# A change to a kernel

A Trainium2 kernel in raw Bass. Each change is traced through the code before it is run; then its result is given, and at the end why.

## The inputs

From the reference program:

~~~python
D_MODEL = 1024
BATCH = 1
SEQ = 512
DEPTH = 2
N_MIXERS = 2
D_FF = 2816
NORM_EPS = 1e-6
CHUNK = 64
HG_DK = 128
HG_HEADS = D_MODEL // HG_DK
HG_DV = D_MODEL // HG_HEADS
HG_IN = 4 * D_MODEL
N_HG_LAYERS = (DEPTH + 1) // 2
GD_QK_HEADS = 8
GD_V_HEADS = 16
GD_DK = 128
GD_DV = 128
GD_KEY = GD_QK_HEADS * GD_DK
GD_VAL = GD_V_HEADS * GD_DV
GD_QKV = 2 * GD_KEY + GD_VAL
GD_CONV = 4
GD_IN = GD_QKV + GD_VAL + 2 * GD_V_HEADS
N_GD_LAYERS = DEPTH // 2
kernel_name = "hgrn2_gdn_macaron_sandwich_trunk"
_drawn_inputs = setup_inputs
def setup_inputs(seed: int = 0) -> dict:
    key = jax.random.key(seed)
    ks = jax.random.split(key, 16)
    def nrm(k, shape, scale):
        return jax.random.normal(k, shape, jnp.float32) * scale
    dt = jnp.exp(jax.random.uniform(ks[13], (N_GD_LAYERS, GD_V_HEADS), jnp.float32,
                                    minval=math.log(1e-3), maxval=math.log(1e-1)))
    return {
        "x": nrm(ks[0], (BATCH, SEQ, D_MODEL), 1.0),
        "norm_gains": 1.0 + nrm(ks[1], (DEPTH, 6, D_MODEL), 0.02),
        "ffn1_w_in": nrm(ks[2], (DEPTH, D_MODEL, 2 * D_FF), D_MODEL ** -0.5),
        "ffn1_w_out": nrm(ks[3], (DEPTH, D_FF, D_MODEL), D_FF ** -0.5),
        "ffn2_w_in": nrm(ks[4], (DEPTH, D_MODEL, 2 * D_FF), D_MODEL ** -0.5),
        "ffn2_w_out": nrm(ks[5], (DEPTH, D_FF, D_MODEL), D_FF ** -0.5),
        "hg_w_in": nrm(ks[6], (N_HG_LAYERS, D_MODEL, HG_IN), D_MODEL ** -0.5),
        "hg_lower_bounds": 1.0 + nrm(ks[7], (N_HG_LAYERS, HG_HEADS * HG_DK), 0.1),
        "hg_norm_gain": 1.0 + nrm(ks[8], (N_HG_LAYERS, HG_DV), 0.02),
        "hg_w_out": nrm(ks[9], (N_HG_LAYERS, HG_HEADS * HG_DV, D_MODEL), D_MODEL ** -0.5),
        "gd_w_in": nrm(ks[10], (N_GD_LAYERS, D_MODEL, GD_IN), D_MODEL ** -0.5),
        "gd_conv_w": nrm(ks[11], (N_GD_LAYERS, GD_CONV, GD_QKV), GD_CONV ** -0.5),
        "gd_a_log": jnp.log(jax.random.uniform(ks[12], (N_GD_LAYERS, GD_V_HEADS), jnp.float32,
                                                minval=1.0, maxval=16.0)),
        "gd_dt_bias": dt + jnp.log(-jnp.expm1(-dt)),
        "gd_norm_gain": 1.0 + nrm(ks[14], (N_GD_LAYERS, GD_DV), 0.02),
        "gd_w_out": nrm(ks[15], (N_GD_LAYERS, GD_VAL, D_MODEL), GD_VAL ** -0.5),
    }
def setup_inputs(seed=0):
    import zlib
    import numpy as np
    out = dict(_drawn_inputs(seed))
    spreads = {}
    factors = {}
    for name, (base, spread) in spreads.items():
        noise = np.random.default_rng([zlib.crc32(name.encode()), seed]).standard_normal(out[name].shape)
        drawn = base * np.exp(spread * noise) if base else spread * noise
        out[name] = __import__('jax').numpy.asarray(drawn.astype(out[name].dtype))
    for name, factor in factors.items():
        out[name] = (out[name] * factor).astype(out[name].dtype)
    return out
~~~

## The kernel

This version passes the check below. Parts that the changes do not touch are left out, as marked.

~~~python
import concourse.bass as bass
from concourse import mybir
from contextlib import ExitStack
P = 128
TOK = 512
D = 1024
KD = D // P
FF = 2816
KF = FF // P
# ... lines 10 to 15 stand in the diff
GROUPS = 8
VH = 16
TAPS = 4
# ... lines 19 to 21 left out
TILES = 2 * NT
# ... lines 23 to 26 left out
CUTS = {"ffn": [0, 6, 12, 17, 22], "hg": [0, 8], "gd": [0, 8, 16]}
def trunk(nc, A, out, kinds=("ffn", "hg", "ffn", "ffn", "gd", "ffn")):
# ... lines 29 to 33 left out
    IN_UNITS = {"ffn": 2 * KF, "hg": 4 * HEADS, "gd": 1 + 6 * GROUPS}
# ... lines 35 to 42 left out
    with ctx:
        def sb(name, shape, dt=f32):
            return ctx.enter_context(nc.sbuf_tensor(name, shape, dt))
        def sem(name):
            return ctx.enter_context(nc.semaphore(name))
        x = sb("resid", [P, KD, TOK])
        h_hi = sb("h_hi", [P, KD, TOK], f32r)
        with nc.sbuf_tensor("m", [P, KD, TOK], f32) as m:
            pass
        h_lo = sb("h_lo", [P, KD, TOK], f32r)
        raw = sb("raw", [P, RING, UNIT])
        w_hi = sb("w_hi", [P, RING, UNIT], f32r)
# ... lines 55 to 65 stand in the diff
        ident = sb("ident", [P, P])
        upper = sb("upper", [P, P])
        with ExitStack() as region:
            def part(name, shape, dt=f32):
                return region.enter_context(nc.sbuf_tensor(name, shape, dt))
            act_hi = part("act_hi", [P, KF, TOK], f32r)
            act_lo = part("act_lo", [P, KF, TOK], f32r)
        with ExitStack() as region:
            def part(name, shape, dt=f32):
                return region.enter_context(nc.sbuf_tensor(name, shape, dt))
            o_hi = part("o_hi", [P, HEADS, TOK], f32r)
# ... lines 77 to 85 stand in the diff
            state = part("state", [P, NCH - 1, P])
            scan_keep = part("scan_keep", [P, TOK])
            causal = part("causal", [P, P])
            bound = part("bound", [P, HEADS])
            bound_rest = part("bound_rest", [P, HEADS])
            bound_tmp = part("bound_tmp", [P, 3, HEADS])
            hg_gain = part("hg_gain", [P, 1])
        with ExitStack() as region:
            def part(name, shape, dt=f32):
                return region.enter_context(nc.sbuf_tensor(name, shape, dt))
            with nc.sbuf_tensor("go_lo", [P, VH, TOK], f32r) as go_lo:
                pass
            gd_o = part("gd_o", [P, VH, TOK])
            with ExitStack() as inner:
                go_hi = inner.enter_context(nc.sbuf_tensor("go_hi", [P, EARLY, TOK], f32r))
            at = part("at", [P, TILES, P])
# ... lines 102 to 121 left out
            block_mask = part("block_mask", [P, 4])
            half_mask = part("half_mask", [P, 2])
# ... lines 124 to 129 stand in the diff
        ab_in, ab_exp = flat(attn)[0:AB, 0:TOK], flat(attn)[0:AB, TOK:2 * TOK]
        keep_rows, g_step = flat(at)[0:AB, 0:TOK], flat(at)[0:AB, TOK:2 * TOK]
# ... lines 132 to 142 left out
        bank = [ctx.enter_context(nc.psum_tensor(f"bank{i}", [P, TOK], f32)) for i in range(2)]
        four_banks = ctx.enter_context(nc.psum_tensor("bank", [P, 4 * TOK], f32))
# ... lines 145 to 148 left out
        lo_split = sem("lo_split")
# ... lines 150 to 152 left out
        const_made = sem("const_made")
# ... lines 154 to 232 left out
        vn_ready = sem("vn_ready")
        s_made = sem("s_made")
# ... lines 235 to 240 stand in the diff
        og_normed = sem("og_normed")
        og_ready = sem("og_ready")
# ... lines 243 to 265 left out
        q_scaled = sem("q_scaled")
# ... lines 267 to 270 left out
        g_scaled = sem("g_scaled")
        g_silu = sem("g_silu")
        scores_made = sem("scores_made")
        probs_ready = sem("probs_ready")
        ds_made = sem("ds_made")
# ... lines 276 to 281 stand in the diff
        o_normed = sem("o_normed")
        o_gated = sem("o_gated")
        o_hi_ready = sem("o_hi_ready")
        o_ready = sem("o_ready")
# ... lines 286 to 289 left out
        SKEW = KD - RING
# ... lines 291 to 346 left out
        def _(sp):
# ... lines 348 to 352 left out
            sp.wait_ge(lo_split, KD)
            def load(u, src, n=UNIT):
                if u[0] >= RING or not isinstance(u[1], int):
                    wait(sp, lo_split, count(u) - RING + 1 + SKEW)
                sp.dma_start(raw[:, u[0] % RING, 0:n], src).then_inc(raw_loaded[u[0] % RING], 16)
            def ffn(s):
                u0 = first_unit[s]
# ... lines 360 to 394 left out
            def deltanet(s):
                u0 = first_unit[s]
# ... lines 397 to 432 left out
        def _(act):
            def split(u):
# ... lines 435 to 437 left out
                nc.scalar.activation(w_hi[:, u[0] % RING, :], raw[:, u[0] % RING, :], ACT.Copy).then_inc(hi_split, 1)
# ... lines 439 to 446 left out
            def pre(s):
                for c in range(KD):
                    if s == 0:
                        cols = slice(c * P, (c + 1) * P)
                        act.wait_ge(first_loaded[c], 32)
                        nc.scalar.activation(w_hi[:, :, cols], raw[:, :, cols], ACT.Copy).then_inc(hi_split, 1)
                        act.wait_ge(const_loaded, N_CONST)
                        act.wait_ge(const_made, 3)
                    else:
                        act.wait_ge(x_ready, KD * (s - 1) + c + 1)
                    nc.scalar.activation(h_hi[:, c, :], x[:, c, :], ACT.Copy, scale=pre_gain(s, c)).then_inc(h_hi_ready, 1)
# ... lines 458 to 465 left out
            def ffn(s):
                u0 = first_unit[s]
                n0 = ffn_no[s] * KF
                def pair(u, n, par, first=False):
# ... lines 470 to 478 left out
                    nc.scalar.activation(act_hi[:, bass.ds(n, 1), :].rearrange("p a n -> p (a n)"), prod, ACT.Copy).then_inc(act_hi_ready, 1)
# ... lines 480 to 485 left out
            def out_tiles(s):
# ... lines 487 to 489 left out
                def four(i, last=False):
                    for t in range(max(tiles, 2)):
# ... lines 492 to 501 left out
                        nc.scalar.activation(m[:, bass.ds(c, 1), :].rearrange("p a n -> p (a n)"), bank[t % 2][:], ACT.Copy).then_inc(m_copied, 1)
# ... lines 503 to 511 left out
            def hgrn2(s):
                u0 = first_unit[s]
                act.wait_ge(hg_const, 4)
                nc.scalar.activation(bound_tmp[:, 2, :], bound_tmp[:, 1, :], ACT.Exp).then_inc(hg_const, 1)
                def step(j, gemm, chain):
                    u = (u0, 4 * j) if not isinstance(j, int) else (u0 + 4 * j, 0)
                    if chain:
                        act.wait_ge(v_transposed, j)
                        nc.scalar.activation(v_tok[:].rearrange("p t v -> p (t v)"), bank[2][:], ACT.Copy).then_inc(v_copied, 1)
# ... lines 521 to 537 left out
                        nc.scalar.activation(e_end[:], b_end[:], ACT.Exp).then_inc(end_ready, 1)
                        split(ahead(u, 5))
# ... lines 540 to 545 stand in the diff
                        act.wait_ge(o_summed, j)
                        wait(act, o_normed, j - 1)
                        nc.scalar.activation(o_rms[:], bank[3][:], ACT.Ln, bias=eps[:, 0:1], scale=1.0 / P).then_inc(o_logged, 1)
                        act.wait_ge(o_logged, j)
                        nc.scalar.activation(o_rms[:], o_rms[:], ACT.Exp, scale=-0.5).then_inc(o_root, 1)
                        act.wait_ge(o_gated, j)
                        nc.scalar.activation(o_hi[:, bass.ds(j - 1, 1), :].rearrange("p a n -> p (a n)"), o_fm[:], ACT.Copy).then_inc(o_hi_ready, 1)
                    if gemm:
                        act.wait_ge(q_scaled, j + 1)
                        nc.scalar.activation(q_act[:], q_in[:], ACT.Silu).then_inc(q_silu, 1)
                        split(ahead(u, 7))
                        act.wait_ge(g_scaled, j + 1)
                        nc.scalar.activation(g_act[:], g_in[:], ACT.Silu).then_inc(g_silu, 1)
# ... lines 559 to 564 left out
            def deltanet(s):
                u0 = first_unit[s]
                def copy(dst, src, scale=1.0):
                    return nc.scalar.activation(dst, src, ACT.Copy, scale=scale)
# ... lines 569 to 617 left out
                def keys_by_token(n):
                    act.wait_ge(k_trans, n + 1)
                    wait(act, s_made, 6 * n)
                    copy(kt[:], bank[4][:]).then_inc(kt_ready, 1)
                def values_by_token(n, e):
                    act.wait_ge(v_trans, 2 * n + e + 1)
                    wait(act, r_made, 6 * n)
                    copy(vt[:, e, :, :], bank[5 + e][:].rearrange("p (t v) -> p t v", v=P)).then_inc(vt_ready, 1)
                def gammas(n):
                    for e in range(2):
                        act.wait_ge(d_made, 2 * n + e + 1)
                        gamma = attn[:, e * NT:(e + 1) * NT, :]
                        nc.scalar.activation(gamma, gamma, ACT.Exp).then_inc(gam_ready, 1)
# ... lines 631 to 633 left out
                def evict_p5(n):
                    act.wait_ge(p5_made, n + 1)
                    copy(prod5[32:64, :, :], by_tile(3, SUB)[32:64, 0:TILES, :], -1.0)
                    copy(prod5[96:128, :, :], by_tile(3, SUB)[96:128, 0:TILES, :], -1.0).then_inc(p5_ready, 1)
                def evict_t5(n):
                    act.wait_ge(t5_made, n + 1)
                    copy(half_6[32:64, :, 0:32], by_tile(4, SUB)[32:64, 0:TILES, :]).then_inc(t5_ready, 1)
                def evict_u5(n):
                    act.wait_ge(u5_made, n + 1)
                    copy(inv_t[0:32, :, 32:64], by_tile(5, SUB)[0:32, 0:TILES, :])
                    copy(inv_t[64:96, :, 96:128], by_tile(5, SUB)[64:96, 0:TILES, :]).then_inc(u5_ready, 1)
                def evict_p6(n):
                    act.wait_ge(p6_made, n + 1)
                    copy(half_6[64:128, :, :], by_tile(6 if n else 2, CH)[64:128, :, :], -1.0).then_inc(p6_ready, 1)
                def evict_u6(n):
                    act.wait_ge(u6_made, n + 1)
                    copy(inv_t[0:CH, :, CH:P], by_tile(3, CH)[0:CH, :, :]).then_inc(u6_ready, 1)
                def new_value(g, t):
                    for e in range(2):
# ... lines 653 to 655 left out
                        copy(v_new[:, e, :], bank[5 + e][:, 0:P]).then_inc(vn_ready, 1)
                def out_square(g):
                    for e in range(2):
# ... lines 659 to 664 stand in the diff
                        nc.scalar.activation(y[:, e, :], bank[5 + e][:], ACT.Ln, bias=eps[:, 0:1], scale=1.0 / P).then_inc(on_logged, 1)
                    for e in range(2):
                        act.wait_ge(on_logged, 2 * g + e + 1)
                        nc.scalar.activation(y[:, e, :], y[:, e, :], ACT.Exp, scale=-0.5).then_inc(on_root, 1)
                def step(j):
# ... lines 670 to 690 left out
                    new_value(g, 3)
                    query_silu(j)
# ... lines 693 to 700 stand in the diff
                    row_gammas(j)
                    part_of(n0 + 5)
# ... lines 703 to 724 left out
                def head_high(i):
                    k = head_order[i]
                    act.wait_ge(og_ready, 2 * (k % KD) + k // KD + 1)
                    if i >= EARLY:
                        act.wait_ge(unit_used, u0 + z_unit(GROUPS - 1, 1) + 1)
                    copy(Highs()[:, k, :], gd_o[:, k, :]).then_inc(go_split, 1)
# ... lines 731 to 763 left out
                nc.scalar.activation(ab_exp, ab_exp, ACT.Ln, bias=ones[0:AB, 0:1]).then_inc(ab_act, 1)
# ... lines 765 to 813 left out
        def _(dve):
# ... lines 815 to 841 left out
            def ffn(s):
                u0 = first_unit[s]
                n0 = ffn_no[s] * KF
                def pair(u, n, b, first=False):
# ... lines 846 to 858 left out
                    nc.vector.tensor_tensor(act_lo[:, bass.ds(n, 1), :].rearrange("p a n -> p (a n)"), prod,
                                            act_hi[:, bass.ds(n, 1), :].rearrange("p a n -> p (a n)").bitcast(f32), ALU.subtract).then_inc(act_ready, 1)
# ... lines 861 to 877 left out
            def hgrn2(s):
                TT = nc.vector.tensor_tensor
                u0 = first_unit[s]
                dve.wait_ge(hg_loaded, N_HG)
                TT(bound_tmp[:, 1, :], bound_tmp[:, 0, :], bound_tmp[:, 0, :], ALU.subtract).then_inc(hg_const, 1)
# ... lines 883 to 889 left out
                TT(bound_tmp[:, 0, :], bound_tmp[:, 1, :], bound_tmp[:, 2, :], ALU.mult).then_inc(hg_const, 1)
                dve.wait_ge(hg_const, 7)
                TT(bound[:], bound_tmp[:, 0, :], bound_tmp[:, 0, :], ALU.subtract).then_inc(hg_const, 1)
# ... lines 893 to 902 left out
                def step(j, gemm, chain):
                    u = (u0, 4 * j) if not isinstance(j, int) else (u0 + 4 * j, 0)
                    tb = (0, 1, 0, 1) if chain else (0, 1, 2, 3)
                    TT = nc.vector.tensor_tensor
# ... lines 907 to 910 left out
                    if gemm:
# ... lines 912 to 916 left out
                        TT(f_in[:], bank[tb[0]][:], r, ALU.mult).then_inc(f_scaled, 1)
# ... lines 918 to 930 left out
                    if gemm:
# ... lines 932 to 942 left out
                        TT(by_chunk(b_mid), by_chunk(b), by_chunk(b)[:, :, CH // 2:CH // 2 + 1].to_broadcast([P, NCH, CH]), ALU.subtract).then_inc(b_centered, 1)
                        wait(dve, end_ready, j)
                        TT(by_chunk(b_end), by_chunk(b)[:, :, CH - 1:CH].to_broadcast([P, NCH, CH]), by_chunk(b), ALU.subtract).then_inc(b_ended, 1)
                        dve.wait_ge(unit_used, count(u) + 2)
                        wait(dve, v_transposed, j)
                        TT(v_fm[:], bank[tb[1]][:], r, ALU.mult).then_inc(i_scaled, 1)
# ... lines 949 to 954 stand in the diff
                        wait(dve, o_gated, j - 1)
                        nc.vector.scalar_tensor_tensor(out=osq[:], in0=bank[2][:], scalar=hg_gain[:], in1=o_rms[:], op0=ALU.mult, op1=ALU.mult).then_inc(o_normed, 1)
                        dve.wait_ge(o_normed, j)
                        wait(dve, o_ready, j - 1)
                        dve.wait_ge(g_silu, j)
                        TT(o_fm[:], osq[:], g_act[:], ALU.mult).then_inc(o_gated, 1)
                    if gemm:
                        dve.wait_ge(unit_used, count(u) + 3)
                        wait(dve, q_silu, j)
                        TT(q_in[:], bank[tb[2]][:], r, ALU.mult).then_inc(q_scaled, 1)
                    if chain:
                        dve.wait_ge(o_hi_ready, j)
                        TT(o_lo[:, bass.ds(j - 1, 1), :].rearrange("p a n -> p (a n)"), o_fm[:],
                           o_hi[:, bass.ds(j - 1, 1), :].rearrange("p a n -> p (a n)").bitcast(f32), ALU.subtract).then_inc(o_ready, 1)
                    if gemm:
                        dve.wait_ge(q_silu, j + 1)
                        TT(q_cen[:], q_act[:], e_pos[:], ALU.mult).then_inc(q_cen_ready, 1)
# ... lines 972 to 974 left out
                        TT(g_in[:], bank[tb[3]][:], r, ALU.mult).then_inc(g_scaled, 1)
# ... lines 976 to 981 left out
            def deltanet(s):
                TT = nc.vector.tensor_tensor
# ... lines 984 to 986 left out
                u0 = first_unit[s]
# ... lines 988 to 991 left out
                def drain(n, c):
                    dve.wait_ge(unit_used, u0 + n + 1)
                    wait(dve, conv_mac, 4 * c)
                    TT(pre[:, TAPS - 1:TAPS - 1 + TOK], bank[unit_bank(n)][:], r, ALU.mult).then_inc(drained, 1)
# ... lines 996 to 1018 left out
                def gate_out(g, e):
                    n = z_unit(g, e)
                    dve.wait_ge(unit_used, u0 + n + 1)
                    wait(dve, og_ready, 2 * (g - 1) + e + 1)
                    TT(z_a[:, e, :], bank[unit_bank(n)][:], r, ALU.mult).then_inc(drained, 1)
                def key_norm(i):
                    dve.wait_ge(k_root, i + 1)
                    TT(gd_o[:, i, :], gd_o[:, i, :], k_root_tile[:, i, :] if i < 4 else late_root(i), ALU.mult).then_inc(kn_ready, 1)
# ... lines 1027 to 1044 left out
                def substitute(cols):
                    for c in cols:
# ... lines 1047 to 1055 left out
                        TT(below, below, part, ALU.add).then_inc(lane_sub, 1)
# ... lines 1057 to 1073 left out
                def decayed_keys(n):
                    if n:
                        dve.wait_ge(kk_made, n)
                    for e in range(2):
                        dve.wait_ge(gam_ready, 2 * n + e + 1)
                        TT(at[:, tiles(e), :], attn[:, tiles(e), :], by_tile(3 if n else 2, P), ALU.mult).then_inc(at_ready, 1)
# ... lines 1080 to 1082 left out
                def probs_out(n):
                    dve.wait_ge(qk_made, n + 1)
                    for e in range(2):
                        TT(attn[:, tiles(e), :], attn[:, tiles(e), :], by_tile(7, P), ALU.mult).then_inc(pt_ready, 1)
# ... lines 1087 to 1098 left out
                def memory(g, t):
                    for e in range(2):
# ... lines 1101 to 1103 left out
                            TS(mem[:, e, 1, :], bank[3 + e][:, 0:P], 1.0, None, ALU.mult).then_inc(mem_ready, 1)
                        else:
# ... lines 1106 to 1111 stand in the diff
                        STT(out=y[:, e, :], in0=bank[(7, 2)[e]][:], scalar=gd_gain[:], in1=y[:, e, :],
                            op0=ALU.mult, op1=ALU.mult).then_inc(og_normed, 1)
                def out_gate(g, e):
                    dve.wait_ge(og_normed, 2 * g + e + 1)
                    dve.wait_ge(z_silu, 2 * g + e + 1)
                    TT(gd_o[:, place(g, e), :], y[:, e, :], z_a[:, e, :], ALU.mult).then_inc(og_ready, 1)
                def step(j):
# ... lines 1119 to 1161 left out
                    query(j, (1,))
                    lo(n0 + 4)
# ... lines 1164 to 1169 stand in the diff
                    decayed_keys(j)
                    if g == 0:
# ... lines 1172 to 1187 left out
                def head_low(i):
                    k = head_order[i]
                    dve.wait_ge(go_split, i + 1)
                    TT(Lows()[:, k, :], gd_o[:, k, :], Highs()[:, k, :].bitcast(f32), ALU.subtract).then_inc(go_ready, 1)
                def last_step(j):
# ... lines 1193 to 1211 left out
                    residual(g, 3)
                    lo(n0 + 4)
# ... lines 1214 to 1219 stand in the diff
                    out_gate(g, 0)
                    out_gate(g, 1)
# ... lines 1222 to 1229 left out
                dve.wait_ge(unit_used, u0 + 1)
                TT(ab_in, bank[0][0:AB, :], rms[0:AB, 0, :], ALU.mult).then_inc(drained, 1)
# ... lines 1232 to 1245 left out
                STT(out=g_row_tile[0:VH, :], in0=ab_in[0:VH, :], scalar=0.0, in1=ab_exp[0:VH, :], op0=ALU.min, op1=ALU.subtract).then_inc(ab_dve, 1)
# ... lines 1247 to 1254 left out
                TT(tab[:, 5, :, :], src[:, :, 0:VH], tab[:, 0, :, :], ALU.subtract).then_inc(ab_dve, 1)
# ... lines 1256 to 1261 left out
                TT(tab[:, 3, :, :], bank[3][:, 0:NT * VH].rearrange("p (t h) -> p t h", h=VH), tab[:, 0, :, :], ALU.subtract).then_inc(ab_dve, 1)
                dve.wait_ge(ab_dve, 11)
                TT(tab[:, 3, :, :], tab[:, 3, :, :], tab[:, 2, :, :], ALU.add).then_inc(ab_dve, 1)
# ... lines 1265 to 1292 left out
                dve.wait_ge(ab_act, 7)
                for j in range(1, GROUPS):
# ... lines 1295 to 1301 stand in the diff
            dve.wait_ge(const_made, 3)
            for c in range(KD):
                cols = slice(c * P, (c + 1) * P)
                dve.wait_ge(hi_split, c + 1)
                nc.vector.tensor_tensor(w_lo[:, :, cols], raw[:, :, cols], w_hi[:, :, cols].bitcast(f32), ALU.subtract).then_inc(lo_split, 1)
                low(0, c)
            for s, kind in enumerate(kinds):
                {"ffn": ffn, "hg": hgrn2, "gd": deltanet}[kind](s)
                boundary(s + 1)
        @block.gpsimd
        def _(pool):
            def total(q, c, par, first=False):
                pool.wait_ge(sq_done, KD * q + c + 1)
                if first:
# ... lines 1316 to 1337 left out
            def hgrn2(s):
                def head(j):
# ... lines 1340 to 1342 left out
                    nc.gpsimd.tensor_tensor(k_end[:], key[:], e_end[:], ALU.mult).then_inc(k_end_ready, 1)
                    pool.wait_ge(q_silu, j + 1)
                    wait(pool, o_made, j)
                    nc.gpsimd.tensor_tensor(q_int[:], q_act[:], e_all[:], ALU.mult).then_inc(q_int_ready, 1)
# ... lines 1347 to 1349 left out
            def deltanet(s):
# ... lines 1351 to 1365 left out
                TTp(lane_w[:], lane_g[:, 0, :, :], lane_g[:, 1, :, :], ALU.subtract).then_inc(lane_w_ready, 1)
                pool.wait_ge(lane_w_ready, 1)
                for x in range(2):
                    TTp(lane_n[x], lane_g[:, 0, x, :].unsqueeze(2).to_broadcast([P, SUB, SUB]),
                        lane_w[:, x, :].unsqueeze(1).to_broadcast([P, SUB, SUB]), ALU.subtract).then_inc(lane_diff, 1)
# ... lines 1371 to 1436 left out
        def _(pe):
            PASSES = ((0, 0), (0, 1), (1, 0))
            def sum_partitions(q):
# ... lines 1440 to 1443 left out
                nc.tensor.matmul(bank[4][:], ones[:], sq[:, POOLED % 2, :], start=False, stop=True).then_inc(sum_ready, 1)
            def blocks(dst, u, cols, moving, ks, first, last):
                r = u[0] % RING
                for n, k in enumerate(ks):
                    for wl, ml in PASSES:
                        w = (w_hi, w_lo)[wl][:, r, (cols + n) * P:(cols + n + 1) * P]
                        ins = nc.tensor.matmul(dst, w, moving[ml][:, k, :],
                                               start=first and n == 0 and (wl, ml) == (0, 0),
                                               stop=last and n == len(ks) - 1 and wl == 1)
                return ins
            def head_start(s):
                u0 = first_unit[s]
                if s:
                    pe.wait_ge(lo_split, u0 + RING + SKEW)
                for k in range(KD):
                    if s == 0:
                        pe.wait_ge(lo_split, k + 1)
# ... lines 1461 to 1467 left out
            def ffn(s):
                u0 = first_unit[s]
                n0 = ffn_no[s] * KF
                head_start(s)
                def four(i, banks):
                    for q in range(RING):
                        u = (u0 + q, 4 * i) if not isinstance(i, int) else (u0 + 4 * i + q, 0)
                        pe.wait_ge(lo_split, count(u) + 1 + SKEW)
                        if banks[q] < 5:
                            pe.wait_ge((gate_scaled, up_scaled)[q % 2], n0 + 2 * i + q // 2 - 1)
                        blocks(bank[banks[q]][:], u, 0, (h_hi, h_lo), range(KD), True, True).then_inc(unit_used, 1)
                four(1, (5, 6, 2, 3))
                with pe.Fori(2, 2 * KF // RING) as i:
                    four(i, (0, 1, 2, 3))
                def ready(k):
# ... lines 1483 to 1489 stand in the diff
                v0 = first_unit[s] + IN_UNITS[kinds[s]]
                def four(i, peeled=False):
                    for t in range(max(tiles, 2)):
                        if peeled and t == 0 and first_tile:
                            first_tile()
                            continue
                        c = tiles * i + t
                        if not peeled or t >= 2:
                            pe.wait_ge(m_copied, KD * s + c - 1)
                        for q in range(n_u):
# ... lines 1500 to 1506 stand in the diff
                            else:
                                ins = blocks(bank[t % 2][:], u, 0, moving, range(cuts[q], cuts[q + 1]), q == 0, q == n_u - 1)
                            ins.then_inc(unit_used, 1)
                step = max(tiles, 2) // tiles
                four(0, True)
                with pe.Fori(step, KD // tiles, step) as i:
                    four(i)
                sum_partitions(2 * s + 1)
            def hgrn2(s):
                u0 = first_unit[s]
                MM = nc.tensor.matmul
                head_start(s)
                def step(j, gemm, chain):
# ... lines 1520 to 1529 stand in the diff
                            pe.wait_ge(lo_split, count(u) + 1 + SKEW)
                            pe.wait_ge(free[t], j + (t >= 2))
                        ins = blocks(bank[t % 2][:], u, 2 * p, (h_hi, h_lo), [2 * p, 2 * p + 1], p == 0, p == 3)
# ... lines 1533 to 1539 stand in the diff
                        pe.wait_ge(ident_made, 4)
                        pe.wait_ge(i_scaled, j)
                        pe.wait_ge(q_scaled, j)
# ... lines 1543 to 1546 left out
                    piece()
                    if chain:
# ... lines 1549 to 1551 left out
                        for t in range(NT):
                            ins = MM(bank[5][:, t * P:(t + 1) * P], k_cen[:, t * P:(t + 1) * P],
# ... lines 1554 to 1560 stand in the diff
                        ins.then_inc(k_transposed, 1)
                    piece()
                    piece()
                    if chain:
# ... lines 1565 to 1567 left out
                        for n in range(NCH - 1):
                            r0 = n % 2 * CH
                            ins = MM(bank[6 + n % 2][:, n // 2 * P:(n // 2 + 1) * P], k_tok[r0:r0 + CH, n // 2, :],
                                     v_tok[r0:r0 + CH, n // 2, :], start=True, stop=True)
                        ins.then_inc(ds_made, 1)
                    for _ in range(4):
                        piece()
                    if chain:
# ... lines 1576 to 1578 left out
                        for t in range(NT):
                            MM(bank[2][:, t * P:(t + 1) * P], v_tok[:, t, :], probs[:, t, :], start=True, stop=False)
                            for n in (2 * t, 2 * t + 1):
                                if n:
# ... lines 1583 to 1593 stand in the diff
                step(1, True, True)
                with pe.Fori(2, HEADS) as j:
                    step(j, True, True)
# ... lines 1597 to 1603 stand in the diff
                u0 = first_unit[s]
                free_at = {4: 1, 5: 2, 6: 5, 7: 6, 9: 7, 10: 8}
                def chunk(b, t):
                    return bank[b][:, t * P:(t + 1) * P]
                def unit(n, parts):
                    if parts[0] == 0:
                        pe.wait_ge(lo_split, u0 + n + 1 + SKEW)
# ... lines 1611 to 1614 left out
                    for p in parts:
                        for x in range(4 * p, 4 * p + 4):
                            k, (wl, ml) = x // 3, PASSES[x % 3]
                            ins = MM(bank[unit_bank(n)][:], (w_hi, w_lo)[wl][:, (u0 + n) % RING, k * P:(k + 1) * P], (h_hi, h_lo)[ml][:, k, :],
# ... lines 1619 to 1621 left out
                def key_sum(i):
# ... lines 1623 to 1627 left out
                    MM(bank[4 + i][:], ones[:], y[:, i % 2, :], start=True, stop=True).then_inc(k_summed, 1)
# ... lines 1629 to 1640 left out
                def late_key_sum(i):
# ... lines 1642 to 1646 left out
                    MM(bank[5 + i % 2][:], ones[:], late_root(i), start=True, stop=True).then_inc(k_summed, 1)
# ... lines 1648 to 1685 left out
                def query_sum(n):
# ... lines 1687 to 1690 left out
                    MM(bank[2 if n else 3][:], ones[:], qn, start=True, stop=True).then_inc(q_summed, 1)
# ... lines 1692 to 1733 left out
                def new_values(g, t):
# ... lines 1735 to 1737 left out
                    for e in range(2):
# ... lines 1739 to 1741 left out
                        MM(bank[5 + e][:, 0:P], inv_t[:, e * NT + t, :], rhs, start=True, stop=True).then_inc(wr_made, 1)
                def state_add(g, t):
                    if g == 1 and t == 0:
                        pe.wait_ge(kkd_copied, 4)
                    for e in range(2):
                        pe.wait_ge(vd_ready, 6 * g + 2 * t + e + 1)
                        MM(bank[3 + e][:, 0:P], kt[:, t * P:(t + 1) * P], v_dec[:, e, :], start=True, stop=True).then_inc(s_made, 1)
                def state_read(g, t):
                    for e in range(2):
                        pe.wait_ge(mem_ready, 6 * g + 2 * (t - 1) + e + 1)
                        MM(bank[3 + e][:, 0:P], key_at(g, t), mem[:, e, t % 2, :], start=True, stop=True).then_inc(ks_made, 1)
                    pe.wait_ge(qg_ready, 2 * (g + 1))
                    for e in range(2):
                        MM(chunk((7, 2)[e], t), mem[:, e, t % 2, :], q_g[:, e, t * P:(t + 1) * P], start=True, stop=False)
                def attend(g, t):
                    for e in range(2):
                        pe.wait_ge(vn_ready, 8 * g + 2 * t + e + 1)
                        pe.wait_ge(pt_masked, 2 * g + 2)
                        ins = MM(chunk((7, 2)[e], t), v_new[:, e, :], attn[:, e * NT + t, :], start=t == 0, stop=True)
                        if t == NT - 1:
# ... lines 1762 to 1769 stand in the diff
                    first = 10 if j == 1 else q_unit(j)
                    todo = [(n, p) for n in range(first, q_unit(j + 1) if level else z_unit(g, 1) + 1) for p in range(6)]
                    def piece(m=1):
                        for n, p in todo[:m]:
                            unit(n, [p])
                        del todo[:m]
                    new_values(g, 0)
                    piece(each)
                    state_add(g, 0)
                    piece(each)
                    attend(g, 0)
                    for t in (1, 2):
                        state_read(g, t)
                        piece(each)
                        new_values(g, t)
                        piece(each)
                        state_add(g, t)
                        piece(each)
                        attend(g, t)
                    state_read(g, 3)
                    piece(each)
                    new_values(g, 3)
                    if level:
                        key_gram(j)
# ... lines 1794 to 1803 stand in the diff
                            late_key_sum(5)
                        piece()
                        level_p5(j)
                        piece(2)
# ... lines 1808 to 1812 left out
                        piece()
                        value_transpose(j, 0)
                        piece(2)
                        level_u5(j)
                        piece(2)
# ... lines 1818 to 1842 left out
                MM(bank[3][:, 0:NT * VH], ident[:, P - 1:P].to_broadcast([P, P]), tab[:, 0, :, :].rearrange("p t h -> p (t h)"), start=True, stop=True).then_inc(last_made, 1)
# ... lines 1844 to 1868 left out
                def first_tile():
                    v0 = u0 + IN_UNITS["gd"]
                    pe.wait_ge(drained, IN_UNITS["gd"])
                    pe.wait_ge(lo_split, v0 + 2 + SKEW)
# ... lines 1873 to 1883 left out
def kernel(**inputs):
# ... lines 1885 to 1892 left out
    hg = pack_cols(np, a["hg_w_in"][0]).reshape(4, HEADS, P, UNIT)[[1, 2, 0, 3]].transpose(1, 0, 2, 3)
# ... lines 1894 to 1932 left out
~~~

## The check

Each version is built for the chip and then run in the instruction-level simulator with its race detector on. The run must end, and the outputs must be finite and agree with the reference within bounds. A version can fail by a data race, a semaphore race, a deadlock, NaN or inf, wrong values, a read of memory that it has not written, or a refusal by the build. The simulator fills memory that was never written with NaN and refuses most reads of bytes that still belong to an earlier tile.

## Change 1, to the kernel above

~~~diff
--- before.py
+++ after.py
@@ -10,6 +10,7 @@
 UNIT = KD * P
 RING = 4
 HEADS = 8
+EARLY_HEADS = 7
 CH = 64
 NCH = TOK // CH
 NT = TOK // P
@@ -55,11 +56,15 @@
         w_lo = sb("w_lo", [P, RING, UNIT], f32r)
         gains = sb("gain_table", [P, 12 * KD])
         half_gains = sb("half_gains", [P, 12 * KD])
+        with nc.sbuf_tensor("ones_r", [P, P], f32r) as ones_r:
+            pass
         ones = sb("ones", [P, P])
         eps = sb("eps", [P, LINE])
         sq = sb("sq", [P, 2, TOK])
         acc = sb("acc", [P, TOK])
         rms = sb("rms", [P, 2, TOK])
+        with nc.sbuf_tensor("y_low", [P, 2, TOK], f32r) as y_low:
+            pass
         y = sb("y", [P, 2, TOK])
         gate = sb("gate", [P, TOK])
         up = sb("up", [P, TOK])
@@ -77,9 +82,13 @@
             o_lo = part("o_lo", [P, HEADS, TOK], f32r)
             f_in, g_in = gate, up
             (sig, forget, key, logf, b, b_mid, b_end, e_pos, e_neg, e_all, e_end, v_fm, q_in, q_act, g_act,
-             q_cen, k_cen, q_int, k_end, osq, o_rms, o_fm) = [part(n, [P, TOK]) for n in (
+             q_cen, k_cen, q_int, k_end, o_rms, o_fm) = [part(n, [P, TOK]) for n in (
                 "sig", "forget", "key", "logf", "b", "b_mid", "b_end", "e_pos", "e_neg", "e_all", "e_end", "v_fm",
-                "q_in", "q_act", "g_act", "q_cen", "k_cen", "q_int", "k_end", "osq", "o_rms", "o_fm")]
+                "q_in", "q_act", "g_act", "q_cen", "k_cen", "q_int", "k_end", "o_rms", "o_fm")]
+            with nc.sbuf_tensor("osq_low", [P, TOK], f32r) as osq_low:
+                pass
+            osq = part("osq", [P, TOK])
+            osq_high = part("osq_high", [P, TOK], f32r)
             v_tok = part("v_tok", [P, NT, P])
             k_tok = part("k_tok", [P, NT, P])
             probs = part("probs", [P, NT, P])
@@ -124,6 +133,7 @@
             gd_gain = part("gd_gain", [P, 1])
             gd_ab = part("gd_ab", [AB, 2])
             ea = part("ea", [AB, 1])
+            y_high = part("y_high", [P, 2, TOK], f32r)
         qn, lane_tmp, q_a = sq[:, 0, :], sq[:, 1, :], rms[:, 1, :]
         def flat(t):
             return t[:].rearrange("p a b -> p (a b)")
@@ -235,6 +245,8 @@
         mem_ready = sem("mem_ready")
         og_made = sem("og_made")
         og_squared = sem("og_squared")
+        og_high = sem("og_high")
+        og_low = sem("og_low")
         on_summed = sem("on_summed")
         on_logged = sem("on_logged")
         on_root = sem("on_root")
@@ -276,6 +288,8 @@
         state_ready = sem("state_ready")
         o_made = sem("o_made")
         o_squared = sem("o_squared")
+        o_high = sem("o_high")
+        o_low = sem("o_low")
         o_summed = sem("o_summed")
         o_logged = sem("o_logged")
         o_root = sem("o_root")
@@ -540,6 +554,8 @@
                     if chain:
                         act.wait_ge(o_made, j)
                         nc.scalar.activation(osq[:], bank[2][:], ACT.Square).then_inc(o_squared, 1)
+                        act.wait_ge(o_squared, j)
+                        nc.scalar.activation(osq_high[:], osq[:], ACT.Copy).then_inc(o_high, 1)
                     if gemm:
                         split(ahead(u, 6))
                     if chain:
@@ -659,6 +675,9 @@
                         act.wait_ge(og_made, 2 * g + e + 1)
                         wait(act, og_ready, 2 * (g - 1) + e + 1)
                         nc.scalar.activation(y[:, e, :], bank[(7, 2)[e]][:], ACT.Square).then_inc(og_squared, 1)
+                    for e in range(2):
+                        act.wait_ge(og_squared, 2 * g + e + 1)
+                        copy(y_high[:, e, :], y[:, e, :]).then_inc(og_high, 1)
                 def out_root(g):
                     for e in range(2):
                         act.wait_ge(on_summed, 2 * g + e + 1)
@@ -693,8 +712,8 @@
                     out_square(g)
                     query_square(j)
                     act.preload_act_table_set("natural_log_exp_and_others")
+                    gammas(j)
                     out_root(g)
-                    gammas(j)
                     if g == 0:
                         key_root(4)
                         key_root(5)
@@ -949,6 +968,10 @@
                         split(ahead(u, 5))
                         dve.wait_ge(neg_ready, j + 1)
                         TT(k_cen[:], key[:], e_neg[:], ALU.mult).then_inc(k_cen_ready, 1)
+                    if chain:
+                        dve.wait_ge(o_high, j)
+                        TT(osq_low[:], osq[:], osq_high[:].bitcast(f32), ALU.subtract).then_inc(o_low, 1)
+                    if gemm:
                         split(ahead(u, 6))
                     if chain:
                         dve.wait_ge(o_root, j)
@@ -1106,6 +1129,10 @@
                             dve.wait_ge(mem_ready, 6 * g + 2 * t + e - 1)
                             STT(out=mem[:, e, (t + 1) % 2, :], in0=mem[:, e, t % 2, :], scalar=tab[:, 4, t, h:h + 1],
                                 in1=bank[3 + e][:, 0:P], op0=ALU.mult, op1=ALU.add).then_inc(mem_ready, 1)
+                def out_low(g):
+                    for e in range(2):
+                        dve.wait_ge(og_high, 2 * g + e + 1)
+                        TT(y_low[:, e, :], y[:, e, :], y_high[:, e, :].bitcast(f32), ALU.subtract).then_inc(og_low, 1)
                 def out_norm(g):
                     for e in range(2):
                         dve.wait_ge(on_root, 2 * g + e + 1)
@@ -1164,6 +1191,7 @@
                     query(j, (2, 3))
                     log_gamma(j, 0)
                     log_gamma(j, 1)
+                    out_low(g)
                     value_drain(j, 0)
                     value(j, 0, (0, 1, 2))
                     out_norm(g)
@@ -1214,6 +1242,7 @@
                     for i in range(5, 9):
                         head_low(i)
                     gate_out(g, 1)
+                    out_low(g)
                     for i in range(9, EARLY):
                         head_low(i)
                     out_norm(g)
@@ -1295,7 +1324,7 @@
                     step(j)
                 last_step(GROUPS)
                 out_splits(s)
-            nc.vector.memset(ones[:], 1.0).then_inc(const_made, 1)
+            nc.vector.memset(ones_r[:].bitcast(f32), 1.0).then_inc(const_made, 1)
             nc.vector.memset(eps[:], 1e-6).then_inc(const_made, 1)
             dve.wait_ge(const_loaded, N_CONST)
             nc.vector.tensor_scalar(half_gains[:], gains[:], 0.5, None, ALU.mult).then_inc(const_made, 1)
@@ -1483,7 +1512,7 @@
                     if k in (0, KF - 2, KF - 1):
                         pe.wait_ge(act_ready, n0 + max(k + 1, KF - 2))
                 out_proj(s, (act_hi, act_lo), ready)
-            def out_proj(s, moving, ready, first_tile=None):
+            def out_proj(s, moving, ready, first_tile=None, begun=0):
                 cuts = CUTS[kinds[s]]
                 n_u = len(cuts) - 1
                 tiles = RING // n_u
@@ -1500,7 +1529,10 @@
                             k = t * n_u + q
                             u = (v0 + k, 4 * i) if not isinstance(i, int) else (v0 + k + 4 * i, 0)
                             pe.wait_ge(lo_split, count(u) + 1 + SKEW)
-                            if peeled and t == 0:
+                            if peeled and t < begun:
+                                ready(EARLY_HEADS)
+                                ins = blocks(bank[t][:], u, EARLY_HEADS, moving, [EARLY_HEADS], False, True)
+                            elif peeled and t == 0:
                                 for k in range(cuts[q], cuts[q + 1]):
                                     ready(k)
                                     ins = blocks(bank[t % 2][:], u, k - cuts[q], moving, [k], k == 0, k == cuts[-1] - 1)
@@ -1520,10 +1552,26 @@
                     first = isinstance(j, int)
                     free = (f_scaled if first else q_scaled, i_scaled if first else g_scaled, f_scaled, i_scaled)
                     at = [0]
+                    def out_block():
+                        c, k = at[0] // EARLY_HEADS, at[0] % EARLY_HEADS
+                        at[0] += 1
+                        if c == 2:
+                            return
+                        if at[0] == 1:
+                            pe.wait_ge(o_ready, EARLY_HEADS)
+                            pe.wait_ge(q_scaled, HEADS)
+                        if k == 0:
+                            pe.wait_ge(lo_split, u0 + IN_UNITS["hg"] + c + 1 + SKEW)
+                        if c == 1 and k == 0:
+                            pe.wait_ge(g_scaled, HEADS)
+                        blocks(bank[c][:], (u0 + IN_UNITS["hg"] + c, 0), k, (o_hi, o_lo), [k], k == 0, False)
                     def piece():
+                        if not gemm:
+                            out_block()
+                            return
                         t, p = at[0] // 4, at[0] % 4
                         at[0] += 1
-                        if not gemm or t == 4:
+                        if t == 4:
                             return
                         u = (u0 + t, 4 * j)
                         if p == 0:
@@ -1533,7 +1581,7 @@
                         if p == 3:
                             ins.then_inc(unit_used, 1)
                     piece()
-                    if first:
+                    if first and gemm:
                         for _ in range(4):
                             piece()
                     if chain:
@@ -1554,7 +1602,8 @@
                                      q_cen[:, t * P:(t + 1) * P], start=True, stop=True)
                         ins.then_inc(scores_made, 1)
                         pe.wait_ge(k_end_ready, j)
-                        pe.wait_ge(g_scaled, j)
+                        if first and j == 1:
+                            pe.wait_ge(g_scaled, 1)
                         wait(pe, o_logged, j - 1)
                         for t in range(NT):
                             ins = nc.tensor.transpose(bank[3][:, t * P:(t + 1) * P], k_end[:, t * P:(t + 1) * P], ident[:])
@@ -1583,11 +1632,13 @@
                                     ins = MM(bank[2][:, n * CH:(n + 1) * CH], state[:, n - 1, :],
                                              q_int[:, n * CH:(n + 1) * CH], start=False, stop=n % 2 == 1)
                         ins.then_inc(o_made, 1)
-                    for _ in range(3):
+                    for _ in range(3 if gemm else 1):
                         piece()
                     if chain:
-                        pe.wait_ge(o_squared, j)
-                        MM(bank[3][:], ones[:], osq[:], start=True, stop=True).then_inc(o_summed, 1)
+                        pe.wait_ge(o_high, j)
+                        MM(bank[3][:], ones_r[:], osq_high[:], start=True, stop=False)
+                        pe.wait_ge(o_low, j)
+                        MM(bank[3][:], ones_r[:], osq_low[:], start=False, stop=True).then_inc(o_summed, 1)
                     piece()
                     for _ in range(4):
                         piece()
@@ -1597,7 +1648,7 @@
                 step(HEADS, False, True)
                 def ready(k):
                     pe.wait_ge(o_ready, k + 1)
-                out_proj(s, (o_hi, o_lo), ready)
+                out_proj(s, (o_hi, o_lo), ready, begun=2)
             def deltanet(s):
                 MM = nc.tensor.matmul
                 head_start(s)
@@ -1762,8 +1813,10 @@
                             ins.then_inc(og_made, 1)
                 def out_sums(g):
                     for e in range(2):
-                        pe.wait_ge(og_squared, 2 * g + e + 1)
-                        MM(bank[5 + e][:], ones[:], y[:, e, :], start=True, stop=True).then_inc(on_summed, 1)
+                        pe.wait_ge(og_high, 2 * g + e + 1)
+                        MM(bank[5 + e][:], ones_r[:], y_high[:, e, :], start=True, stop=False)
+                        pe.wait_ge(og_low, 2 * g + e + 1)
+                        MM(bank[5 + e][:], ones_r[:], y_low[:, e, :], start=False, stop=True).then_inc(on_summed, 1)
                 def step(j, each):
                     g = j - 1
                     level = j < GROUPS
@@ -1794,10 +1847,10 @@
                         key_transpose(j)
                     piece(each)
                     attend(g, 3)
-                    piece(2 * each)
+                    piece(5 if level else 2)
                     out_sums(g)
                     if level:
-                        piece(4)
+                        piece(1)
                         query_sum(j)
                         if j == 1:
                             late_key_sum(4)
~~~

### Trace

1. The diff, hunk by hunk.
- `EARLY_HEADS = 7`.
- `ones_r` shares `ones`' bytes, and `y_low` shares `y`'s.
- HG region: `osq_low` shares `osq`'s bytes; `osq_high` adds 2 KiB.
- GD region: `y_high` adds 4 KiB.
- New semaphores `og_high`, `og_low`, `o_high`, `o_low`.
- ACT adds the high copies and moves `gammas(j)` before `out_root(g)`.
- DVE adds the `osq_low` subtract and `out_low`; the memset of ones goes through `ones_r`.
- PE: `out_proj` gains `begun`. `out_block` fills banks 0 and 1 in the last HG step. The `g_scaled` wait is narrowed. Both sums become two f32r passes. Piece counts around `out_sums` change.

2. Names and bytes. `with nc.sbuf_tensor("ones_r", ...)` closes before `sb("ones", [P, P])`. Both take 512 bytes, so they share one address, as `m` and `h_lo` do. Does anybody read `ones` unwritten? The memset writes the same bytes and still increments `const_made`. 1.0 is exact in any rounding. Both operands of each new matmul are f32r. The memset writes an f32 view of an f32r tensor; whether the builder objects to that producer, the Trainium skill does not say. No refusal follows from the code.

3. Space. The common part is six 16 KiB buffers (96 KiB), `sq`, `acc`, `rms`, `y`, `gate`, `up` (18 KiB), and about 2.3 KiB of tables: about 116.3 KiB. The HG region is 32 KiB for `o_hi` and `o_lo`, 23 tiles of 2 KiB (46), 6 KiB for three token tiles, 3.5 for `state`, 2 for `scan_keep`, and about 0.7 for `causal` and the small ones. In bytes: 32768 + 47104 + 6144 + 3584 + 2048 + 512 + (5*32 + 4) = 92324. The common printed tiles: 98304 + 18432 + 768 + 512 + 1024 = 119040, plus `eps`. Sum 211364, plus `eps` (`LINE` is left out), against about 212992. It fits if `eps` and alignment stay below about 1.6 KB. The GD list is partly left out, so its total cannot be formed.

4. HG square. ACT: `Square` into `osq`, wait `o_squared >= j`, copy to `osq_high`, increment `o_high`. DVE: `wait_ge(o_high, j)`, then `osq_low = osq - osq_high` in place, element on the same element. PE: high pass `start=True, stop=False`, then after `o_low` the low pass `start=False, stop=True`, into bank 3. Is `osq_high` overwritten while PE reads it? ACT has waited `o_summed >= j-1` in the previous trip. Is `osq_low` overwritten early? DVE writes `osq` only after `o_root >= j`, which follows `o_summed >= j`. Closed both ways.

5. Can the new DVE wait block PE? In a middle trip j=4, DVE waits `o_high >= 4` before `split(ahead(u, 6))`. ACT's Square needs only `o_made >= 4` and stands before ACT's `split(ahead(u, 6))`. PE raises `o_made` before its three pieces, and the weights of those pieces belong to the current step, split in the previous trip. The DVE work of this trip preceding the wait is ahead of it in both versions except split 6, which is now behind. No cycle.

6. Last HG step, `step(HEADS, False, True)`. Pieces: 1, then 1, then 2, then 4, then 1, then the sum, then 1 and 4: 14 = 2 * 7. The first four-piece block is skipped by `if first and gemm`. So c=0 takes k=0..6 and c=1 takes k=0..6; a surplus call returns at `c == 2`. Lines 1543 to 1546 are out, which cannot hurt a surplus but a shortage would need pieces removed; the visible count already suffices.

7. Bank ownership there. Bank 0 last held the q product; `q_scaled >= 8` clears it. Bank 1 held g; `g_scaled >= 8` is waited at c=1, k=0. Both come from DVE step 7, whose inputs are the 16 pieces of PE step 7 (1+1+2+4+3+1+4). `o_ready >= 7` means heads 0..6 are in `o_hi` and `o_lo`, also from DVE step 7, after `o_summed` 7. The chain of step 8 uses banks 2, 3, 5, 6, 7 in printed lines. Per the Trainium skill's PSUM page, `first_mm` clears bits only in its own bank, so groups left open in banks 0 and 1 survive the others.

8. Weights: `ahead(u, 4..7)` in step 7 gives v0..v0+3, so units v0 and v0+1 are split before the step ends. `out_block` waits `lo_split` for them. `out_proj` has `tiles = 4`, `n_u = 1`: for t=0 and t=1 it runs `blocks(bank[t], u, 7, moving, [7], False, True)`, column block 7 with head 7 after `o_ready >= 8`, then `unit_used`. Each output tile gets heads 0..7 once, with `start` only at k=0. Increments stay one per unit, in order.

9. The narrowed `g_scaled` wait. DVE uses `tb = (0, 1, 2, 3)` only without a chain, so bank 3 holds a g product only before step 1. `if first and j == 1` covers it. For j >= 2 g lies in bank 1, whose reuse waits `free[1]`. Bank 3's own reader is covered by `o_logged >= j-1`. Closed.

10. GD sums. ACT copies `y_high` after `og_squared`; DVE subtracts after `og_high`; PE waits both. Next group's `y_high` copy follows ACT's own `on_summed` waits in `out_root`, so both readers have finished. `y` is rewritten by Ln only after `on_summed`.

11. GD order: PE out_sums needs `og_low`; DVE reaches `out_low(g)` after `log_gamma(j, 1)`; ACT's `out_square` needs `og_made` and the previous group's `og_ready`. ACT's `gammas(j)` needs `d_made`, raised before `out_low`. Exp is in `natural_log_exp_and_others`, preloaded above. Now 5 pieces rather than `2 * each` precede the sum. With `each` 1, 10 + 5 = 15 pieces enter a third unit. Its bank may need `value_drain(j, 0)`, which comes after `out_low` but before `out_norm`; nothing before it awaits `on_summed`. Total 16 in both versions if `each` is 1. In the last step 10 + 2 = 12 pieces are the two z units, which DVE's `gate_out(g, 1)` awaits before `out_low`; they precede `out_sums`. The call values of `each` are left out; 12 for two units agrees with 1.

12. Last GD step: DVE runs `head_low(5..8)` before `out_low`. Could ACT place `head_high(5..8)` behind `out_root`, closing a cycle through `on_summed`? ACT's last step is in lines left out, so this stays open and is not counted as a fault.

13. Weighing. No printed line shows a fault. The riskiest new access is the early accumulation into banks 0 and 1, closed by `pe.wait_ge(q_scaled, HEADS)`, `pe.wait_ge(g_scaled, HEADS)` and `pe.wait_ge(o_ready, EARLY_HEADS)`. Remaining risks are the unseen GD space total, the unseen ACT order of the last step and the f32 memset feeding an f32r operand. The forecast is a pass.

Verdict before the run: it passes the check (chance of passing: 77 in 100).

### Result

The version read memory that it had not written, or went out of bounds.

~~~text
RuntimeError: Attempt to read data for sbuf tensor ones (id: 16) accessed memory that's potentially conflicting with
  - ones_r (line 59, 
~~~

## Trying a fix

The message says that a read of `ones` (id 16) met bytes that conflict with `ones_r` from line 59; the text is cut there. `ones_r` closes before `ones = sb("ones", [P, P])`, so both have one address. The change moved the only printed write to `nc.vector.memset(ones_r[:].bitcast(f32), 1.0)`, so the bytes belong to `ones_r` and nothing writes `ones`. Yet `sum_partitions`, `key_sum`, `late_key_sum`, `query_sum` and the Ln `bias=ones[0:AB, 0:1]` still read it. Equal bytes do not transfer ownership. The repair here gives both dtypes one owner. Making the name `ones` an f32 view of `ones_r` mends every reader at once, also any in left-out lines, without 512 more bytes. The `y` and `osq` pairs are rewritten under each name before being read under it.

~~~diff
--- before.py
+++ after.py
@@ -57,7 +57,6 @@
         gains = sb("gain_table", [P, 12 * KD])
         half_gains = sb("half_gains", [P, 12 * KD])
-        with nc.sbuf_tensor("ones_r", [P, P], f32r) as ones_r:
-            pass
-        ones = sb("ones", [P, P])
+        ones_r = sb("ones_r", [P, P], f32r)
+        ones = ones_r[:].bitcast(f32)
         eps = sb("eps", [P, LINE])
         sq = sb("sq", [P, 2, TOK])
~~~

One tensor now owns the 512 bytes: the memset writes it, the f32 sums read it as f32 and the new sums as f32r, and the space total and `const_made` counts stay. New risk: `ones[:]` now slices a view instead of a tensor. The failed read may also have hidden a later fault, such as the unseen ACT order in the last GD step or a race around the early output blocks. Both weigh less than the plain closure of this fault. Chance of passing: 74 in 100.

The patched version passed the check.

The pass bears out that the fault lay in reading `ones` over bytes written only as `ones_r`, and it shows that `ones[:]` may slice a view. The patched version was not run on a chip. The patch only quiets the check: addresses, instructions and counts stay as change 1 had them, and nothing is given up. "nothing writes `ones`" holds for the printed lines; for left-out lines it was a guess.

## Why change 1 failed

The deciding rule comes from the message and the stated check: most reads must go through the tensor that owns the bytes. Before the change `nc.vector.memset(ones[:], 1.0)` wrote under the name that all readers used. The values were never wrong: both views are 4-byte and hold the bit pattern of 1.0, and `const_made` still counts that memset. By the code a chip would read 1.0, so only the checker objects (not run on a chip).

The trace in hindsight. Step 2 went wrong. It asked "Does anybody read `ones` unwritten?" and closed with "The memset writes the same bytes and still increments `const_made`". That assumes that ownership follows bytes, while the stated check refuses most reads of bytes that still belong to another tile. Listing writers and readers per name would have shown it.

The aliases `osq_low` and `y_low` stay in the patched version, which passes.

Step 13 is false where it says "No printed line shows a fault": the printed memset writes `ones_r`, and the printed `sum_partitions` reads `ones[:]`. It ranked the accumulation in banks 0 and 1 as the riskiest access and the `memset` only as a doubt about f32 feeding f32r. The patched version keeps that bitcast memset, so the build accepts it. The doubts of steps 3, 11 and 12 about space and the last step are not faults either: the patched version keeps those lines and the same space.

To carry over. When a change lays a second tensor name over the same SBUF bytes and moves a write to the new name, look for every read under the old name that no newer write under the old name precedes: this simulator refuses most such reads even where the bytes hold the right value.
